# A change to a kernel

A Trainium2 kernel in raw Bass. Each change is traced through the code before it is run; then its result is given, and at the end why.

## The inputs

From the reference program:

~~~python
D_MODEL = 1024
BATCH = 1
SEQ = 256
DEPTH = 2
HEAD_DIM = 64
ROPE_DIM = HEAD_DIM // 4
ROPE_THETA = 500000.0
NORM_EPS = 1e-6
NEG_INF = -1e30
FORCE_SCORE = 1e6
MOBA_HEADS = D_MODEL // (2 * HEAD_DIM)
MOBA_BLOCK = 256
MOBA_TOPK = 3
MOBA_QCHUNK = 32
DIFF_HEADS = D_MODEL // (4 * HEAD_DIM)
DIFF_VDIM = 2 * HEAD_DIM
DIFF_QCHUNK = 128
MOBA_W = MOBA_HEADS * HEAD_DIM
DIFF_QK_W = DIFF_HEADS * 2 * HEAD_DIM
DIFF_V_W = DIFF_HEADS * DIFF_VDIM
EVEN_IN = 3 * MOBA_W + 2 * DIFF_QK_W + DIFF_V_W
EVEN_MIX = MOBA_W + DIFF_V_W
NSA_HEADS = D_MODEL // HEAD_DIM
NSA_GROUP = 4
NSA_KV_HEADS = NSA_HEADS // NSA_GROUP
CMP_BLOCK = 32
CMP_STRIDE = 16
CMP_HIDDEN = 256
SLC_BLOCK = 64
SLC_TOPN = 16
WINDOW = 512
NSA_QCHUNK = 16
NSA_Q_W = NSA_HEADS * HEAD_DIM
NSA_KV_W = NSA_KV_HEADS * HEAD_DIM
ODD_IN = NSA_Q_W + 6 * NSA_KV_W + 3 * NSA_HEADS
ODD_MIX = NSA_Q_W
MOE_GROUPS = 4
MOE_PER_GROUP = 4
MOE_EXPERTS = MOE_GROUPS * MOE_PER_GROUP
MOE_TOPK = 2
MOE_FF = 256
DEPTH_2 = 1
def setup_inputs(seed=0):
    out = dict(first_inputs(seed))
    for name, value in second_inputs(seed + 1).items():
        if name != "x":
            out[name + "_2"] = value
    return out
def setup_inputs(seed=0):
    import zlib
    import numpy as np
    out = dict(_drawn_inputs(seed))
    spreads = {}
    factors = {'norm1_g': 8.0,
     'norm2_g': 3.541,
     'ev_lambda': 8.0,
     'ev_subln_g': 6.379,
     'od_cmp_pos': 5.244,
     'od_cmp_b1': 8.0,
     'od_cmp_b2': 27.39,
     'moe_bg': 6.619,
     'moe_be': 8.0,
     'b_mod_2': 3.979,
     'conv_b_2': 5.006,
     'd_skip_2': 5.72,
     'ssd_norm_w_2': 6.205,
     'forget_b_2': 25.776,
     'b_router_group_2': 18.442,
     'b_router_expert_2': 56.318,
     'ln2_b_2': 2.822}
    for name, (base, spread) in spreads.items():
        noise = np.random.default_rng([zlib.crc32(name.encode()), seed]).standard_normal(out[name].shape)
        drawn = base * np.exp(spread * noise) if base else spread * noise
        out[name] = jnp.asarray(drawn.astype(out[name].dtype))
    for name, factor in factors.items():
        out[name] = (out[name] * factor).astype(out[name].dtype)
    return out
~~~

## The kernel

This version passes the check below. Parts that the changes do not touch are left out, as marked.

~~~python
import math
from contextlib import ExitStack
import numpy as np
import concourse.bass as bass
from concourse import mybir
F32 = mybir.dt.float32
F32R = mybir.dt.float32r
ALU = mybir.AluOpType
ACT = mybir.ActivationFunctionType
AX = mybir.AxisListType
P = 128
T = 256
TT = T // P
D = 1024
C = D // P
HD = 64
HALF_ROPE = 8
SCALE = HD ** -0.5
NEG = -1e30
RMS_EPS = 1e-6
LN_EPS = 1e-5
ALPHA = 2 ** 0.25
LAMBDA_INIT = 0.8 - 0.6 * math.exp(0.0)
NSLOT = 6
SLOT = 4096
NEARLY, NSMALL = 5, 25
# ... lines 27 to 33 stand in the diff
_n = 0
for _name, _k in PHASES:
    TILE[_name] = _n
    _n += _k
NTILES = _n
def tile_of(name, j):
    return TILE["wo_last"] if name == "wo" and j else TILE[name] + j
def mod_tile_of(G, k):
    return MOD_TILE[G] + k
LOADS_PER_TILE = {}
for _n in range(NTILES):
    LOADS_PER_TILE[_n] = 1
for _moe in ("moe0", "moe1"):
    for _n in range(TILE[_moe], TILE[_moe] + 16):
        LOADS_PER_TILE[_n] = 2
for _n in range(TILE["cmp"], TILE["cmp"] + 2):
    LOADS_PER_TILE[_n] = 1
def slot_of(n):
    return (n + 1) % NSLOT
LANDED = {}
_count = [0] * NSLOT
for _n in range(NTILES):
# ... lines 56 to 64 stand in the diff
                ("h2", 4), ("qkv1", 12), ("cmph", 1), ("att1", 48), ("h3", 4),
                ("h4", 4), ("xs", 4), ("btok", 1), ("gated", 4), ("qk2", 4), ("att2", 8),
                ("merged", 4), ("h5", 4)]
_n = 0
for _name, _k in TRANS_STAGES:
    TRANS[_name] = _n
    _n += _k
TRANS_END = {_name: TRANS[_name] + _k for _name, _k in TRANS_STAGES}
PROJ_STAGES = [("evin", 6, 1, 1), ("evout", 2, 0, 1), ("odin", 6, 1, 1), ("odout", 2, 0, 1),
               ("xbc", 4, 1, 1), ("z", 2, 1, 0), ("ssdo", 2, 1, 1),
               ("atto", 2, 0, 1), ("wo", 2, 0, 1)]
PROJ = {}
PROJ_ACT, PROJ_DVE = [], []
for _name, _k, _a, _d in PROJ_STAGES:
    PROJ[_name] = len(PROJ_ACT)
    for _ in range(_k):
        PROJ_ACT.append((PROJ_ACT[-1] if PROJ_ACT else 0) + _a)
        PROJ_DVE.append((PROJ_DVE[-1] if PROJ_DVE else 0) + _d)
QKV_STEP = [1 + (C * _u + C - 1) // 6 for _u in range(6)]
SOFT = {"att0": 0, "att1": 8, "att2": 24}
OTB = {"att0": 0, "att1": 8, "att2": 16}
ACT_ONCE = {_name: _n + 1 for _n, _name in enumerate(
    ["cact_ready", "lam_exp", "kcmp_out", "cscore_exp", "dt_exp", "dt_ln", "alog_exp"])}
NORMS = ["h0", "h1", "h2", "h3", "h4", "h5"]
# ... lines 89 to 106 left out
class Semaphores(dict):
# ... lines 108 to 116 left out
def emit(nc, ctx, p, rope_dram, out):
# ... lines 118 to 207 left out
    def bc(ap, axis, shape):
        return ap.unsqueeze(axis).broadcast_to(shape)
    fold = cols[:, 320:344]
    thin = PT[:].rearrange("p a b -> p (a b)")[:, 0:T]
    THIN = {"h1": 0, "h3": 1, "h4": 2, "h5": 3}
    FOUR_BANKS = {"h0": None, "h2": 4, "h4": 7, "gated": 8}
    def trans_bank(k):
        for name in FOUR_BANKS:
            if TRANS[name] <= k < TRANS_END[name]:
                return B[4 + k - TRANS[name]]
        return B[4 + k % 2]
    def trans_evacuated(eng, k):
        eng.wait_ge(s["tr_act"] if k % 2 == 0 else s["tr_dve"], k // 2 + 1)
    def stage_transposed(eng, name):
        for k in (TRANS_END[name] - 2, TRANS_END[name] - 1):
            if k >= 0:
                trans_evacuated(eng, k)
    def proj_evacuated(eng, m):
        if PROJ_ACT[m]:
            eng.wait_ge(s["proj_act"], PROJ_ACT[m])
        if PROJ_DVE[m]:
            eng.wait_ge(s["proj_dve"], PROJ_DVE[m])
# ... lines 230 to 239 stand in the diff
        at = BETWEEN[name]
        return at.get((j - 1, 1), ()) + at.get((j, 0), ())
    def mod_chunk_steps(name, t):
        if MOD_WORK[name] is None:
            return []
        g, steps = MOD_WORK[name]
        for n in steps:
            if t < n:
                units = range(4 * C * t // n, 4 * C * (t + 1) // n)
                return [(g, k, [a - C * k for a in units if a // C == k]) for k in range(4)
                        if any(a // C == k for a in units)]
            g, t = g + 1, t - n
        return []
    def mod_group_step(name, t, lag):
        if MOD_WORK[name] is None:
            return None
        g, steps = MOD_WORK[name]
        for n in steps:
            t -= n
            if t == lag:
                return g
            g += 1
# ... lines 262 to 265 left out
    def attention_items(stage_name):
# ... lines 267 to 276 left out
        if stage_name in ("att0", "att2"):
            v0 = 1024 if stage_name == "att0" else QKV_COL[2]
            for c in range(4):
                items.append(dict(
                    soft=u, tr=[k, k + 1], kind="plain", q=c, k=4 + c, gate=None, ot=o + c, ot_first=True,
                    pv=pair_pv(pb, [v0 + (2 * c + i) * HD for i in range(2)], o + c, True, True),
                    forget=2 * c if stage_name == "att2" else None, evac=(OT[:, c, :], B[(o + c) % 2][:, 0:T])))
                u, k = u + 1, k + 2
        if stage_name == "att0":
            for h in range(4):
# ... lines 287 to 293 left out
                items.append(dict(
# ... lines 295 to 297 left out
        if stage_name == "att1":
            for c in range(8):
                g, ot = c // 2, o + c
                for b, (kc0, voff) in enumerate(((16, 3072), (20, 3328))):
                    items.append(dict(
# ... lines 303 to 309 left out
                items.append(dict(
                    soft=None, tr=[k, k + 1], kind="cmp", h=2 * c, pv=pv, ot=ot, ot_first=False, gate=None, forget=None,
                    evac=(OT[:, c, :], B[ot % 2][:, 0:T])))
                k += 2
        return items
    ITEMS = {name: attention_items(name) for name in SOFT}
    ALL = [it for name in ("att0", "att1", "att2") for it in ITEMS[name]]
    READER = {it["soft"]: it["tr"][-1] for it in ALL if it["soft"] is not None}
    LAG = {"att0": 2, "att1": 2, "att2": 1}
    BUFFERS = {"att0": 3, "att1": 3, "att2": 2}
    SCORE_OF, SCORE_BEFORE = {}, {}
    _user = {}
    for _name in ("att0", "att1", "att2"):
        for it in ITEMS[_name]:
            if it["soft"] is not None:
                SCORE_OF[it["soft"]] = (it["soft"] - SOFT[_name]) % BUFFERS[_name]
                SCORE_BEFORE[it["soft"]] = _user.get(SCORE_OF[it["soft"]])
                _user[SCORE_OF[it["soft"]]] = it["soft"]
    PREV_PV = {}
    last_on = {}
    for n, it in enumerate(ALL):
        it["pvn"] = n
# ... lines 332 to 339 stand in the diff
                      wide_out_act=16, wide_out_dve=16, wide_summed=4, wide_added=4, slot_summed=1, slot_w_ready=1,
                      comb_parts=1, x_rounded=2, x_low_made=2)
    def past(name, i):
        return WIDE_COUNT[name] * i
    GATHERS = [(0, 0), (0, 1), (0, 2), (0, 3), (0, 4), (1, 0), (0, 5), (1, 1), (0, 6), (1, 2), (0, 7), (1, 3),
               (1, 4), (1, 5), (1, 6), (1, 7)]
    GATHERED = {it: n + 1 for n, it in enumerate(GATHERS)}
    H_NAME = {it: "wide_h_dve" if it[1] % 2 else "wide_h_act" for it in GATHERS}
    H_OUT = {it: n + 1 for par in range(2) for n, it in enumerate([g for g in GATHERS if g[1] % 2 == par])}
    GATHER_BANK = {it: (7 if it[1] % 2 else 4) if it[0] else 5 + it[1] % 2 for it in GATHERS}
    Pm_flat = Pm[:].rearrange("p a b -> p (a b)")
    PT_flat = PT[:].rearrange("p a b -> p (a b)")
    tmp_flat = tmp[:].rearrange("p a b -> p (a b)")
    dts_flat = dts[:].rearrange("p a b c -> p (a b c)")
    mask_rows, w2c_flat = mask384[:], w2c[:].rearrange("p a b c -> p (a b c)")
    NR, NO = 4, 2
    wide_h = [A_flat[:, 512 * c:512 * (c + 1)] for c in range(C)]
    x_low = A_parts_flat[:, 4 * D:6 * D].rearrange("p (a d) -> p a d", a=TT)
    x_low_small = OT_parts_flat[:, 0:2 * D].rearrange("p (a d) -> p a d", a=TT)
    x_high = pb_parts[:, :, 2 * D + T:3 * D + T]
    wide_sel = pb_parts[:, :, D:2 * D]
    wr0_flat = wr0_parts[:].rearrange("p c n -> p (c n)")
# ... lines 362 to 370 left out
    wT_small = [pb_parts[:, r // 4, 2 * D + T * (r % 4):2 * D + T * (r % 4 + 1)] for r in range(2 * NR)]
# ... lines 372 to 379 left out
    out_low_small = [A_parts_flat[:, 512 * r:512 * (r + 1)] for r in range(NR)]
# ... lines 381 to 388 left out
    wT = [pb_parts[:, r // 4, 2 * D + T * (r % 4 + 1):2 * D + T * (r % 4 + 2)] for r in range(2 * NR)]
# ... lines 390 to 394 left out
    out_high = [OT_parts_flat[:, 512 * r:512 * (r + 1)] for r in range(NR)] + [A_parts_flat[:, 3 * D:3 * D + 512]]
    out_low = [pb_parts[:, b // 2, 512 * (b % 2):512 * (b % 2 + 1)] for b in range(NR)] + [
# ... lines 397 to 420 left out
    def evacuate_p(eng, it, k, copy, done):
# ... lines 422 to 424 left out
        rows, width = (NCMP, T) if it["kind"] == "cmp" else (P, 384)
        copy(PT[0:rows, k % 2, 0:width], B[4 + k % 2][0:rows, 0:width]).then_inc(s[done], 1)
    def routing_exp(act, name):
        i = MOE[name]["idx"]
        act.wait_ge(s["route_shifted"], i + 1)
        nc.scalar.activation(rt[:, :, 0:2, :], rt[:, :, 0:2, :], ACT.Exp).then_inc(s["route_exp"], 1)
    def overflows(eng, name):
        i = MOE[name]["idx"]
# ... lines 433 to 436 left out
    def _(sp):
# ... lines 438 to 440 left out
        def load(n, slot, view, src, wait=True):
# ... lines 442 to 446 left out
        def columns(w, n0, col0, tiles):
            for j in range(tiles):
                n = n0 + j
                load(n, slot_of(n), kview(slot_of(n)),
                     w.rearrange("(c p) n -> p c n", p=P)[:, :, col0 + 512 * j:col0 + 512 * (j + 1)])
# ... lines 452 to 487 left out
        def moe_rest(name, wg, wu, wd):
            i, n_end = MOE[name]["idx"], TILE[name] + (48 if name == "moe2" else 24)
# ... lines 490 to 492 left out
            uv = wu.rearrange("e (c p) f -> e p c f", p=P)
            dv = wd.rearrange("e (k p) d -> e p k d", p=P)
            over = overflows(sp, name)
            with sp.If(over > 0):
                sp.wait_ge(tile_used, n_end)
                with sp.Fori(0, 16) as e:
                    sp.wait_ge(s[f"rest_used{i}"], e + 1)
                    for slot, v, n in ((0, gv, C), (1, uv, C), (2, dv, nk)):
                        dst = ring[slot][:, 0:n * v.shape[-1]].rearrange("p (c f) -> p c f", c=n)
                        sp.dma_start(dst, v[bass.ds(e, 1)].rearrange("o p c f -> (o p) c f")).then_inc(
                            s[f"rest_landed{i}"], 16)
                sp.wait_ge(s[f"rest_used{i}"], 17)
        columns(p["ada_w"][0], TILE["mod_a"], 0, 2)
        sp.dma_start(x[:], p["x"].rearrange("b (a q) d -> q (b a) d", q=P)).then_inc(s["x_loaded"], 16)
        columns(p["ada_w"][0], TILE["mod_a"] + 2, 1024, 2)
        columns(p["ev_w_in"][0], TILE["evin"], 0, 6)
        columns(p["ada_w"][0], TILE["mod_b"], 2048, 8)
        columns(p["ev_w_out"][0], TILE["evout"], 0, 2)
        columns(p["ada_w"][1], TILE["mod_h2"], 0, 4)
        moe_small("moe0", p["moe_w_gate"][0], p["moe_w_up"][0], p["moe_w_down"][0])
        moe_rest("moe0", p["moe_w_gate"][0], p["moe_w_up"][0], p["moe_w_down"][0])
        columns(p["od_w_in"][0], TILE["odin"], 0, 5)
        for j in range(2):
# ... lines 516 to 523 stand in the diff
        columns(p["w_in_2"][0], TILE["z"], 0, 2)
        columns(p["w_in_2"][0], TILE["qkv"], 3088, 3)
        columns(p["w_mod_2"][0], TILE["mod_gated"], 2048, 4)
        columns(p["w_ssd_o_2"][0], TILE["ssdo"], 0, 2)
        columns(p["w_in_2"][0], TILE["gates"], 4632, 4)
        n = TILE["atto"]
        load(n, slot_of(n), kview(slot_of(n), D), p["w_att_o_2"][0].rearrange("(c p) n -> p c n", p=P))
        columns(p["w_o_2"][0], TILE["wo"], 0, 1)
        columns(p["w_mod_2"][0], TILE["mod_merged"], 4096, 2)
        columns(p["w_o_2"][0], TILE["wo_last"], 512, 1)
        columns(p["w_mod_2"][0], TILE["mod_last"], 4096 + 1024, 2)
        moe_slices(p["w_gate_2"][0], p["w_up_2"][0], p["w_down_2"][0])
        moe_rest("moe2", p["w_gate_2"][0], p["w_up_2"][0], p["w_down_2"][0])
        for tt in range(TT):
            sp.wait_ge(s["result"], tt + 1)
            sp.dma_start(out.rearrange("b (a p) d -> p (b a) d", p=P)[:, tt, :], x[:, tt, :]).then_inc(s["stored"], 16)
        sp.wait_ge(s["stored"], 32)
    @block.gpsimd
    def _(pool):
        steps = [0]
        def step(ins):
            steps[0] += 1
            ins.then_inc(s["pool_step"], 1)
# ... lines 547 to 618 left out
        for c0, j in ((0, 0), (512, 1), (1024, 2), (2048, 3), (2560, 4)):
            rope(c0, PROJ["odin"] + j)
# ... lines 621 to 656 left out
    def _(act):
# ... lines 658 to 673 left out
        def small_group(j):
# ... lines 675 to 679 left out
            elif j == 2:
# ... lines 681 to 684 left out
            elif j == 3:
# ... lines 686 to 691 left out
            elif j == 4:
# ... lines 693 to 708 left out
        def thin_copied(hname):
            act.wait_ge(s["thin_made"], THIN[hname] + 1)
            a.copy(thin, B[2][:, 0:T]).then_inc(s["thin_out"], 1)
        def mod_out(G):
            n = MOD_TILES[G]
            tile_ready(act, mod_tile_of(G, n - 1))
            a.copy(mod_raw(G)[:, 0:P * n], B[MOD_RAW_BANK[G]][:, 0:P * n]).then_inc(s["mod_raw_out"], 1)
        def gate_rows(g):
# ... lines 717 to 720 left out
            elif g >= 2:
                act.wait_ge(s["proj_dve"], PROJ_DVE[PROJ["evout" if g == 2 else "odout"] + 1])
            a.copy(gate[:, 0:512], B[6][:])
            a.copy(gate[:, 512:1024], B[7][:]).then_inc(s["gate_rows"], 1)
        def modulated(layer, kind):
            shift, scale = 6 * layer + kind, 6 * layer + kind + 1
            def op(j, bank):
                if j < 2:
                    act.wait_ge(s["mod_ready"], 3 * layer + (3 if kind else 1))
# ... lines 730 to 746 left out
        def attention(name):
            items, lag = ITEMS[name], LAG[name]
            for t in range(len(items) + lag + 2):
# ... lines 750 to 753 left out
                G = mod_group_step(name, t, 0)
                if G is not None:
                    mod_out(G)
# ... lines 757 to 771 left out
                if name == "att2" and t < 4:
# ... lines 773 to 780 left out
        def rounded_pairs(name, tt, high):
            act.wait_ge(s["xn_ready"], MOE[name]["before"] + tt + 1)
            a.copy(pair_chunks(high[:, tt, :]), by_pairs(pb[:, tt, 0:D])).then_inc(s["x_rounded"], 1)
        def pairs_copied(name):
            act.wait_ge(s["pairs_made"], MOE[name]["idx"] + 1)
            a.copy(mod_pairs, B[4][:, 0:16]).then_inc(s["pairs_out"], 1)
        def small_act(name):
            i, n0 = MOE[name]["idx"], TILE[name]
# ... lines 789 to 793 left out
            def silu(half):
                for b in range(NR):
# ... lines 796 to 810 left out
            for b in range(NR):
# ... lines 812 to 816 left out
            for q in range(4):
                for b in range(NR):
                    if b == NR - 1:
                        tile_ready(act, n0 + 2 * C + 2 * q + 1)
                    else:
                        act.wait_ge(s["wide_down"], past("wide_down", i) + (NR - 1) * q + b + 1)
                    a.copy(out_high[b], B[b][:]).then_inc(s["wide_out_act"], 1)
            moe_rest_act(name)
        def moe_rest_act(name):
            i = MOE[name]["idx"]
# ... lines 827 to 837 left out
        def wide_act():
# ... lines 839 to 889 left out
            for q in range(4):
                for b in range(NR + 1):
                    if b < NR:
# ... lines 893 to 897 left out
        mod_out(0)
# ... lines 899 to 908 left out
        attention("att0")
        gate_rows(0)
        trans_out("ob", lambda j, bank: a.activation(OT[:, 4 + 2 * j:6 + 2 * j, :], bank[:], ACT.Copy, scale=subc[:, 0:1]))
        trans_out("h1", modulated(0, 3), [0])
        gate_rows(1)
        tile_ready(act, tile_of("evout", 1))
        rounded_pairs("moe0", 0, x_high_small)
        trans_out("h1", modulated(0, 3), [1])
        thin_copied("h1")
        rounded_pairs("moe0", 1, x_high_small)
        pairs_copied("moe0")
        mod_out(3)
        routing_exp(act, "moe0")
        small_act("moe0")
# ... lines 923 to 930 left out
        for j in range(5):
            trans_out("qkv1", to_A, groups=groups_in("odin", j))
            proj_out("odin", j, odd_out)
        act.wait_ge(s["tail_ready"], 1)
        m = PROJ["odin"] + 5
        a.activation(gts[:, 0, :], B[2 * (m % 2)][:, 0:48], ACT.Sigmoid)
        a.activation(gts[:, 1, :], B[2 * (m % 2) + 1][:, 0:48], ACT.Sigmoid).then_inc(s["proj_act"], 1)
        for kv in range(2):
            act.wait_ge(s["hidden_biased"], kv + 1)
            a.activation(cmph[CMP_ROWS[kv], :], cmph[CMP_ROWS[kv], :], GELU).then_inc(s["hidden_done"], 1)
        trans_out("qkv1", to_A, groups=(8, 9, 10, 11))
        trans_out("cmph", lambda j, bank: a.copy(hidT_c, bank[:, 0:248]))
        act.wait_ge(s["kcmp_ready"], 1)
        a.activation(kcmpT[:], B[6][:, 0:60], ACT.Identity, bias=b2k[:, 0:1]).then_inc(s["act_once"], 1)
        act.wait_ge(s["cscore_shifted"], 1)
        a.activation(pc, pc, ACT.Exp).then_inc(s["act_once"], 1)
        attention("att1")
        gate_rows(2)
        trans_out("h3", modulated(1, 3), [0])
        gate_rows(3)
        act.wait_ge(s["proj_dve"], PROJ_DVE[PROJ["odout"] + 1])
        act.dma_start(rowp[:, 0, :], p["final_g"].partition_broadcast(P)).then_inc(s["rows_param"], 16)
        tile_ready(act, tile_of("odout", 1))
        rounded_pairs("moe1", 0, x_high_small)
        trans_out("h3", modulated(1, 3), [1])
# ... lines 956 to 962 stand in the diff
        thin_copied("h4")
        act.wait_ge(s["dt_abs"], 1)
        a.activation(dts[:, 1], dts[:, 1], ACT.Exp).then_inc(s["act_once"], 1)
        act.wait_ge(s["act_once"], ACT_ONCE["dt_exp"])
        a.activation(dts[:, 2], dts[:, 1], ACT.Ln, bias=1.0).then_inc(s["act_once"], 1)
        a.activation(cs[:, 3, 0:16], alog[:], ACT.Exp).then_inc(s["act_once"], 1)
        act.wait_ge(s["xT_padded"], 1)
        for j in range(4):
            proj_out("xbc", j, lambda j, b0, b1: a.copy(
                xT[:, 4 * j:4 * j + 2, 3:259], b0[:].rearrange("p (c t) -> p c t", t=T)))
            for cc in range(4 * j, 4 * j + 4):
                act.wait_ge(s["conv_done"], cc + 1)
                a.activation(xT[:, cc, 3:259], tmp[:, cc % 2, 0:T], ACT.Silu).then_inc(s["conv_act"], 1)
        act.wait_ge(s["cs_ready"], 1)
        a.activation(cs[:, 1, :], B[7][:, 32:64], ACT.Exp)
        a.activation(cs[:, 2, :], B[7][:, 0:32], ACT.Exp)
        a.copy(cs[:, 0, :], B[7][:, 0:32]).then_inc(s["cs_out"], 1)
        act.wait_ge(s["moe_added"], 2)
        def silu_z(j, b0, b1):
            a.activation(gate1[:, 512 * j:512 * j + 512], b0[:], ACT.Silu)
            return a.activation(gate2[:, 512 * j:512 * j + 512], b1[:], ACT.Silu)
        proj_out("z", 0, silu_z)
# ... lines 985 to 1011 left out
        mod_out(7)
# ... lines 1013 to 1019 left out
        attention("att2")
# ... lines 1021 to 1023 left out
        mod_out(8)
# ... lines 1025 to 1031 left out
        mod_out(9)
# ... lines 1033 to 1035 left out
    def _(dve):
# ... lines 1037 to 1090 left out
        def mod_columns(G):
            dve.wait_ge(s["mod_turned"], G + 1)
            if G >= 8:
                kind = 8 + G
                step(v.tensor_tensor(modc[:, kind, :],
                                     B[MOD_TURN_BANK[G]][:, 0:2 * P].rearrange("p (b r) -> p b r", r=32)[:, :, 0],
                                     col("b_mod_2", 8 * (kind - 12), C), ALU.add))
                step(v.tensor_scalar(modc[:, kind, :], modc[:, kind, :], 1.0, None, ALU.add))
                v.memset(mark[:, 1:2], 0.0).then_inc(s["mod_ready"], 1)
                return
            layer, third = G // 3, G % 3
            dst = modc[:, 2 * G:2 * G + 2, :].rearrange("p a b -> p (a b)")
            bias = col("ada_b", 48 * layer + 16 * third, 16) if layer < 2 else col("b_mod_2", 16 * third, 16)
            step(v.tensor_tensor(dst, B[MOD_TURN_BANK[G]][:].rearrange("p (b r) -> p b r", r=32)[:, :, 0], bias, ALU.add))
            if layer < 2:
                if third != 1:
                    kind = 2 * G + (1 if third == 0 else 0)
                    gain = col("norm1_g" if third == 0 else "norm2_g", 8 * layer, C)
                    step(v.scalar_tensor_tensor(modc[:, kind, :], modc[:, kind, :], 1.0, gain, ALU.add, ALU.mult))
            else:
                part = {0: slice(2 * G + 1, 2 * G + 2), 1: slice(2 * G, 2 * G + 1), 2: slice(2 * G, 2 * G + 2)}[third]
                step(v.tensor_scalar(modc[:, part, :], modc[:, part, :], 1.0, None, ALU.add))
            v.memset(mark[:, 1:2], 0.0).then_inc(s["mod_ready"], 1)
        def attention(name, after_first=None):
            items, lag = ITEMS[name], LAG[name]
            for t in range(len(items) + lag + 2):
# ... lines 1117 to 1161 left out
                G = mod_group_step(name, t, 2)
                if G is not None:
                    mod_columns(G)
        def residual(name, gate, j, tt, alpha=None):
            layer = ("evout", "odout", "wo").index(name)
# ... lines 1167 to 1186 left out
        def residual_norm(name, gate, hname, op):
# ... lines 1188 to 1195 left out
            trans_out(hname, op, [0])
            norm_end(xn, x, 1, False, power).then_inc(s["xn_ready"], 1)
            trans_out(hname, op, [1])
# ... lines 1199 to 1204 left out
        def routing(name):
            i = MOE[name]["idx"]
# ... lines 1207 to 1235 left out
            n = MOE[name]["slots"]
# ... lines 1237 to 1248 left out
        def route_weights(name):
            i = MOE[name]["idx"]
# ... lines 1251 to 1265 left out
        def small_experts(name, gate):
            i, n0 = MOE[name]["idx"], TILE[name]
# ... lines 1268 to 1275 left out
                    rows = slice(64 * b, 64 * (b + 1))
                    ins = v.tensor_reduce(slot_w[rows, :], sums[rows, :, b, :], AX.X, ALU.add)
                step(ins)
                v.memset(mark[:, 1:2], 0.0).then_inc(s["slot_w_ready"], 1)
            def hidden(half):
                for b in range(NR):
                    dve.wait_ge(s["wide_silu"], past("wide_silu", i) + NR * half + b + 1)
                    v.scalar_tensor_tensor(rows_small[b], rows_small[b], slot_w[:, NR * half + b:NR * half + b + 1],
                                           B[b][:, 256:512], ALU.mult, ALU.mult).then_inc(s["wide_hid"], 1)
            def turned(half):
                dve.wait_ge(s["wide_turned"], past("wide_turned", i) + 2 * half + 2)
                v.tensor_copy(hidT_small[half][1], B[7][:]).then_inc(s["wide_hid_dve"], 1)
            def low(q):
                for b in range(NR):
                    dve.wait_ge(s["wide_out_act"], past("wide_out_act", i) + NR * q + b + 1)
                    v.tensor_tensor(out_low_small[b], B[b][:], out_high[b].bitcast(F32),
                                    ALU.subtract).then_inc(s["wide_out_dve"], 1)
            def added(j):
                cols_j = slice(512 * j, 512 * (j + 1))
                for tt in range(TT):
                    dve.wait_ge(s["wide_summed"], past("wide_summed", i) + 2 * j + tt + 1)
                    step(v.tensor_tensor(tmp[:, tt, :], B[5 - j + tt][:], gate[:, cols_j], ALU.mult))
                    xs = x[:, tt, cols_j]
# ... lines 1299 to 1305 stand in the diff
                        route_weights(name)
                        comb_split()
                    if it == (0, 7):
                        slot_columns()
                    if it == (1, C - 1):
                        hidden(0)
                    gathered(*it)
            turned(0)
            hidden(1)
            turned(1)
            low(0)
            low(1)
            dve.wait_ge(s["gate_rows"], 2 * i + 2)
            added(0)
            low(2)
            over = overflows(dve, name)
            low(3)
            added(1)
            moe_rest_dve(name, gate, over)
            v.memset(mark[:, 3:4], 0.0).then_inc(s["moe_added"], 1)
        def moe_rest_dve(name, gate, over):
            i, n = MOE[name]["idx"], MOE[name]["slots"]
            large = name == "moe2"
# ... lines 1329 to 1366 left out
        more = dict(count=dts_flat[:, 0:16], over=dts_flat[:, 16:32],
# ... lines 1368 to 1431 left out
        def wide_experts(gate):
# ... lines 1433 to 1440 left out
            mod_columns(9)
# ... lines 1442 to 1466 left out
            def hidden(half):
                for b in range(4):
                    dve.wait_ge(s["wide_silu"], past("wide_silu", 2) + 5 * half + b + 1)
                    dve.wait_ge(s["wide_inputs"], past("wide_inputs", 2) + 8 * half + 4 + b + 1)
                    v.scalar_tensor_tensor(rows_h[b], rows_h[b], slot_w[:, NR * half + b:NR * half + b + 1], B[b][:],
# ... lines 1472 to 1508 left out
            for q in range(4):
# ... lines 1510 to 1512 left out
                for b in range(NR + 1):
# ... lines 1514 to 1527 left out
        for t, (tile, n, col0, bank) in enumerate(COL_TILES):
# ... lines 1529 to 1535 left out
        mod_columns(0)
# ... lines 1537 to 1549 left out
        attention("att0")
# ... lines 1551 to 1564 left out
        residual_norm("evout", gate1, "h1", modulated(0, 3))
        routing("moe0")
        small_experts("moe0", gate2)
# ... lines 1568 to 1583 left out
        for j in range(5):
            trans_out("qkv1", to_A, groups=groups_in("odin", j))
# ... lines 1586 to 1591 left out
            proj_out("odin", j, odd_out)
        v.memset(mark[:, 1:2], 0.0).then_inc(s["proj_dve"], 1)
        dve.wait_ge(s["b1_loaded"], 32)
        tile_ready(dve, TILE["cmp"] + 1)
# ... lines 1596 to 1623 left out
        attention("att1", compressed_softmax)
        residual_norm("odout", gate1, "h3", modulated(1, 3))
        routing("moe1")
        small_experts("moe1", gate2)
# ... lines 1628 to 1725 left out
        mod_columns(7)
# ... lines 1727 to 1737 left out
        attention("att2")
# ... lines 1739 to 1773 left out
        mod_columns(8)
# ... lines 1775 to 1794 left out
    def _(pe):
# ... lines 1796 to 1809 left out
        def token_transposes(name, src, ready, before, col0=0, tiles=range(TT)):
            for tt in tiles:
                pe.wait_ge(s[ready], before + tt + 1)
                if tt and FOUR_BANKS.get(name):
                    pe.wait_ge(s["mod_ready"], FOUR_BANKS[name])
# ... lines 1815 to 1828 left out
        def project(name, tiles, lhs, first=0, turned=None, between=None):
            for j in range(first, tiles):
# ... lines 1831 to 1834 left out
                for tt in range(TT):
# ... lines 1836 to 1841 left out
                    if tt == 0 and name in ("evout", "odout", "wo"):
# ... lines 1843 to 1847 left out
        def mod_tile(G, k, chunks=range(C)):
            if k == 0 and chunks[0] == 0 and G:
                pe.wait_ge(s["mod_raw_out"], G)
            w = landed_tile(mod_tile_of(G, k))
            c0 = C if G >= 6 else 0
            for c in chunks:
                for q in range(4):
                    ins = mm(B[MOD_RAW_BANK[G]][32 * q:32 * (q + 1), k * P:(k + 1) * P],
                             cact[:, c0 + c:c0 + c + 1].broadcast_to([P, 32]), w[:, c, q * P:(q + 1) * P],
                             start=c == 0, stop=c == C - 1)
            if chunks[-1] == C - 1:
                ins.then_inc(tile_used, 1)
        def mod_turn(G):
            pe.wait_ge(s["mod_raw_out"], G + 1)
            if G:
                pe.wait_ge(s["mod_ready"], G)
            for k in range(MOD_TILES[G]):
                ins = nc.tensor.transpose(B[MOD_TURN_BANK[G]][:, k * P:(k + 1) * P],
                                          mod_raw(G)[:, k * P:(k + 1) * P], ident[:])
            ins.then_inc(s["mod_turned"], 1)
        def mod_group(G):
            for k in range(4):
                mod_tile(G, k)
            mod_turn(G)
        def gate_spread(g):
            pe.wait_ge(s["mod_ready"], 10 if g == 5 else 3 * (g // 2) + (3 if g % 2 else 2))
# ... lines 1874 to 1880 left out
        def attention(name):
            items, lag = ITEMS[name], LAG[name]
            for t in range(len(items) + lag + 1):
# ... lines 1884 to 1902 left out
                G = mod_group_step(name, t, 1)
                if G is not None:
                    mod_turn(G)
                for step in mod_chunk_steps(name, t):
                    mod_tile(*step)
# ... lines 1908 to 1916 left out
                if name == "att2" and t < 4:
# ... lines 1918 to 1925 left out
                if 0 <= t - lag < len(items):
                    it = items[t - lag]
                    for i, k in enumerate(it["tr"]):
                        bank = B[4 + k % 2]
                        trans_evacuated(pe, k - 2)
                        if it["kind"] == "cmp":
# ... lines 1932 to 1943 left out
        def thin_products(w, n, hname, tts=(0, 1)):
            if 0 in tts:
                mm(B[2][:, 0:T], zeros[:], bc(ident[:], 1, [P, 2, P]), start=True, stop=True)
            for tt in tts:
                for g in range(2):
                    trans_evacuated(pe, TRANS[hname] + 2 * tt + g)
# ... lines 1950 to 1955 left out
        def thin_folded(bank, n, hname):
            pe.wait_ge(s["thin_out"], THIN[hname] + 1)
# ... lines 1958 to 1960 left out
        def router(i, hname):
            if i == 0:
                pe.wait_ge(s["small_loads"], 16 * NSMALL)
            thin_products(wr[i], 20, hname, (1,))
            thin_folded(B[7], 20, hname).then_inc(s["router_ready"], 1)
# ... lines 1966 to 1979 left out
        def small_experts(name):
            i, n0 = MOE[name]["idx"], TILE[name]
# ... lines 1982 to 1997 left out
                    h_out(half, c - 2)
                for tt in range(TT):
                    for l, part in enumerate((x_high_small, x_low_small)):
                        ins = mm(bank[:], part[:, tt, c * P:(c + 1) * P],
                                 wide_sel[:, tt, 512 * half:512 * (half + 1)], start=tt + l == 0, stop=tt + l == 2)
                ins.then_inc(s["wide_gathered"], 1)
            def slot_sums():
                pe.wait_ge(s["comb_parts"], past("comb_parts", i) + 1)
                h_out(1, 1)
                for r in range(2 * NR):
                    for tt in range(TT):
                        ins = mm(B[7][:, 4 * r:4 * (r + 1)], wide_sel[:, tt, P * r:P * (r + 1)],
                                 comb_parts[:, tt, :, 2 * r:2 * (r + 1)], start=tt == 0, stop=tt == TT - 1)
                ins.then_inc(s["slot_summed"], 1)
            def inputs(half, k, quad):
                n = n0 + C * half + 2 * k + quad
                pe.wait_ge(landed[slot_of(n)], LANDED[n])
                w = ring[slot_of(n)][:].rearrange("p (e g r f) -> p e g r f", e=4, g=2, r=2)
                for r in range(2):
                    c = 2 * k + r
                    h_out(half, c)
                    for pair in range(2):
# ... lines 2020 to 2027 stand in the diff
                                     w[:, 2 * pair + odd, :, r, :], start=c == 0, stop=c == C - 1)
                        if r and pair:
                            ins.then_inc(tile_used, 1)
                        elif c == C - 1:
                            ins.then_inc(s["wide_inputs"], 1)
            def weights(b):
                if b >= 2:
                    pe.wait_ge(s["wT_out"], past("wT_out", i) + b - 1)
                for j in range(2):
                    for tt in range(TT):
                        ins = nc.tensor.transpose(
                            B[5 + b % 2][:, T * j + P * tt:T * j + P * (tt + 1)],
                            wide_sel[:, tt, P * (2 * b + j):P * (2 * b + j + 1)].bitcast(F32), ident[:])
                ins.then_inc(s["wT_ready"], 1)
            def turn(half):
                if half == 0:
                    h_out(1, C - 2)
                    h_out(1, C - 1)
                else:
                    pe.wait_ge(s["wide_hid_act"], past("wide_hid_act", i) + 1)
                    pe.wait_ge(s["wide_hid_dve"], past("wide_hid_dve", i) + 1)
                pe.wait_ge(s["wide_hid"], past("wide_hid", i) + NR * (half + 1))
                for k in range(2):
                    for r in range(NR):
# ... lines 2052 to 2054 left out
            def down(q, k):
# ... lines 2056 to 2062 left out
                for r in range(NR):
                    if k == 0 and q == 0:
                        pe.wait_ge(s["wide_hid"], past("wide_hid", i) + NR + r + 1)
                    elif k == 0:
                        pe.wait_ge(s["wide_out_dve"], past("wide_out_dve", i) + NR * (q - 1) + r + 1)
                    for b in range(2):
                        slot = P * r + 64 * b
                        ins = mm(B[r][64 * b:64 * (b + 1), :], hidT_small[half][k][:, slot:slot + 64],
                                 w[:, 2 * r + b, :], start=k == 0, stop=k == 1)
                    if r == NR - 1:
                        ins.then_inc(tile_used, 1)
                    elif k:
                        ins.then_inc(s["wide_down"], 1)
            def scatter(q):
                j, half = q // 2, q % 2
                if q == 0:
                    pe.wait_ge(s["wT_out"], past("wT_out", i) + 4)
                for tt in range(TT):
                    if q == 2 and tt:
                        pe.wait_ge(s["wide_added"], past("wide_added", i) + 1)
                    for r in range(NR):
                        for l, part in enumerate((out_high, out_low_small)):
                            if tt == 0:
                                pe.wait_ge(s["wide_out_dve" if l else "wide_out_act"],
                                           past("wide_out_act", i) + NR * q + r + 1)
                            ins = mm(B[5 - j + tt][:], wT_small[NR * half + r][:, P * tt:P * (tt + 1)], part[r],
# ... lines 2089 to 2103 stand in the diff
                    if k < C // 2 - 1:
                        gather(0, 2 * k + 2 + quad)
                    inputs(0, k, quad)
                    if k:
                        gather(1, 2 * (k - 1) + quad)
                    if (k, quad) == (2, 0):
                        slot_sums()
            for c in (C - 2, C - 1):
                gather(1, c)
            for n in range(C):
                inputs(1, n // 2, n % 2)
                if n < NR:
                    weights(n)
                if n == NR:
                    turn(0)
            down(0, 0)
            turn(1)
            down(0, 1)
            for q in range(1, 4):
                down(q, 0)
                scatter(q - 1)
                down(q, 1)
            scatter(3)
            moe_rest_pe(name)
        def moe_rest_pe(name):
            i, large = MOE[name]["idx"], name == "moe2"
# ... lines 2130 to 2167 left out
        def wide_experts():
# ... lines 2169 to 2189 left out
            def slot_sums():
                pe.wait_ge(s["comb_parts"], past("comb_parts", 2) + 1)
                pe.wait_ge(s["more_h_dve"], C // 2)
                for r in range(2 * NR):
# ... lines 2194 to 2205 left out
            def inputs(p, k, quad):
# ... lines 2207 to 2212 left out
                for r in range(2):
# ... lines 2214 to 2216 left out
                    for pair in range(2):
# ... lines 2218 to 2221 left out
                        elif c == 0 and b == NR - 1:
                            pe.wait_ge(s["mod_ready"], 10)
# ... lines 2224 to 2275 left out
            def down(q, k):
# ... lines 2277 to 2282 left out
                for r in range(NR):
# ... lines 2284 to 2298 left out
                if k % 2:
# ... lines 2300 to 2302 left out
                    elif k == 1:
# ... lines 2304 to 2310 left out
            def scatter(q):
# ... lines 2312 to 2316 left out
                for tt in range(TT):
                    if q == 2:
                        pe.wait_ge(s["wide_added"], past("wide_added", 2) + tt + 1)
                    for r in range(NR + 1):
                        turned = (wT[NR * half + r] if r < NR else wT_more[half])[:, P * tt:P * (tt + 1)]
                        for i, part in enumerate((out_high, out_low)):
                            if tt == 0:
                                pe.wait_ge(s["wide_out_dve" if i else "wide_out_act"], past("wide_out_act", 2) + 5 * q + r + 1)
                            ins = mm(B[5 + tt][:], turned, part[r], start=half + r + i == 0,
                                     stop=half == 1 and r + i == NR + 1)
# ... lines 2327 to 2330 left out
            for k in range(2):
                mod_tile(9, k)
# ... lines 2333 to 2335 left out
            mod_turn(9)
# ... lines 2337 to 2379 left out
        mod_tile(0, 0)
# ... lines 2381 to 2383 left out
        mod_tile(0, 1)
        mod_tile(0, 2)
# ... lines 2386 to 2388 left out
        mod_tile(0, 3)
        mod_turn(0)
# ... lines 2391 to 2397 left out
        attention("att0")
# ... lines 2399 to 2412 left out
        pe.wait_ge(s["mod_ready"], 3)
        project("evout", 2, OT, 1)
        token_transposes("h1", xn, "xn_ready", 2, tiles=[0])
        gate_spread(1)
        pe.wait_ge(s["small_loads"], 16 * NSMALL)
        thin_products(wr[0], 20, "h1", (0,))
        token_transposes("h1", xn, "xn_ready", 2, tiles=[1])
        pe.wait_ge(s["gate_rows"], 2)
        small_experts("moe0")
# ... lines 2422 to 2426 left out
        project("odin", 5, hT, turned="h2", between=qkv_group)
        m = PROJ["odin"] + 5
# ... lines 2429 to 2434 left out
        proj_evacuated(pe, PROJ["odin"] + 4)
        pe.wait_ge(s["blocks_ready"], 2)
        w_cmp = []
        for kv in range(2):
            n = TILE["cmp"] + kv
# ... lines 2440 to 2449 left out
        proj_evacuated(pe, PROJ["odin"] + 5)
# ... lines 2451 to 2454 left out
        def hT4(kv, k):
            return hidT_c[:, 124 * k + 64 * kv:124 * k + 64 * kv + 60].rearrange("p (g n) -> p g n", g=4)
        for k in range(2):
            ins = mm(B[6][:, 0:60], w2c[:, k, 0:2, :].rearrange("p e d -> p (e d)"),
                     hT4(0, k).rearrange("p g n -> p (g n)"), start=k == 0, stop=k == 1)
        ins.then_inc(s["kcmp_ready"], 1)
        for g in range(4):
            for k in range(2):
                ins = mm(B[7][0:NCMP, g * HD:(g + 1) * HD], hT4(1, k)[:, g, :], w2c[:, k, 2, :],
                         start=k == 0, stop=k == 1)
        ins.then_inc(s["vcmp_ready"], 1)
        pe.wait_ge(s["act_once"], ACT_ONCE["kcmp_out"])
        pe.wait_ge(s["vcmp_out"], 1)
        for tt in range(TT):
            for h in range(16):
                rows = slice((h % 2) * HD, (h % 2 + 1) * HD)
                slot = 8 * tt + h // 2
                ins = mm(B[6 + h % 2][:, slot * NCMP:(slot + 1) * NCMP],
                         A[rows, h // 2, tt * P:(tt + 1) * P], kcmpT[rows, (h // 4) * NCMP:(h // 4 + 1) * NCMP],
                         start=True, stop=True)
        ins.then_inc(s["cscore_ready"], 1)
        pe.wait_ge(s["cscore_out"], 1)
# ... lines 2477 to 2483 stand in the diff
        thin_products(wr[1], 20, "h3", (0,))
        token_transposes("h3", xn, "xn_ready", 6, tiles=[1])
        pe.wait_ge(s["gate_rows"], 4)
        small_experts("moe1")
        pe.wait_ge(s["moe_added"], 2)
        token_transposes("h4", xn, "xn_ready", 8)
        thin_products(wdf, 24, "h4")
        for j in range(4):
            m = PROJ["xbc"] + j
            w = landed_tile(TILE["xbc"] + j)
            if j >= 2:
                bank_pair_free(m)
            for a in range(4):
                for c in range(C):
                    ins = mm(B[2 * (m % 2) + a // 2][:, (a % 2) * T:(a % 2 + 1) * T], w[:, c, a * P:(a + 1) * P],
                             hT[:, c, :], start=c == 0, stop=c == C - 1)
            ins.then_inc(tile_used, 1)
            if j == 0:
                thin_folded(B[6], 24, "h4").then_inc(s["dt_ready"], 1)
        pe.wait_ge(s["a_ready"], 1)
        for tt in range(TT):
            mm(B[7][:, 16 * tt:16 * tt + 16], tri, dts[:, 4, tt, 0:16], start=True, stop=True)
# ... lines 2506 to 2583 left out
        attention("att2")
# ... lines 2585 to 2601 left out
        for k in range(2):
            mod_tile(8, k)
        project("wo", 2, OT, 1)
        mod_turn(8)
        token_transposes("h5", xn, "xn_ready", 10, tiles=[0])
        pe.wait_ge(s["mod_ready"], 9)
# ... lines 2608 to 2610 left out
_NAMES = ("x c norm1_g norm2_g final_g ada_w ada_b ev_w_in ev_w_out ev_lambda ev_subln_g od_w_in od_w_out "
          "od_cmp_pos od_cmp_w1 od_cmp_b1 od_cmp_w2 od_cmp_b2 moe_wg moe_bg moe_we moe_be moe_w_gate moe_w_up "
          "moe_w_down c_2 w_mod_2 b_mod_2 w_in_2 conv_w_2 conv_b_2 dt_bias_2 a_log_2 d_skip_2 ssd_norm_w_2 "
# ... lines 2614 to 2637 left out
~~~

## The check

Each version is built for the chip and then run in the instruction-level simulator with its race detector on. The run must end, and the outputs must be finite and agree with the reference within bounds. A version can fail by a data race, a semaphore race, a deadlock, NaN or inf, wrong values, a read of memory that it has not written, or a refusal by the build. The simulator fills memory that was never written with NaN and refuses most reads of bytes that still belong to an earlier tile. The race detector takes semaphore waits and drains, with what follows from them, as order. Queue order serves between TensorE's matmuls and transposes, except in the row-tile case below; on another engine it does not order a compute instruction's write after an earlier compute instruction's read, whatever the distance. It also counts as data races, when nothing orders them, two engines on one PSUM bank and 32-partition quadrant, reads included; two matmuls from different row tiles of one tiling mode into one bank and quadrant; and two Pool instructions in which different Q7 cores both read or both write the same 16 partitions, the cores being counted from each operand's start partition. A wait on an engine's compute instruction covers its earlier compute instructions. Most reads of SBUF or PSUM bytes last written under another tensor's name are refused, padding included.

## Change 1, to the kernel above

~~~diff
--- before.py
+++ after.py
@@ -27,7 +27,7 @@
 NCMP = (T - 32) // 16 + 1
 GELU = ACT.Gelu_apprx_tanh
 PHASES = [("mod_a", 4), ("evin", 6), ("mod_b", 8), ("evout", 2), ("mod_h2", 4), ("moe0", 24),
-          ("odin", 5), ("cmp", 2), ("mod_c", 8), ("odout", 2), ("mod_h4", 4), ("moe1", 24),
+          ("odin", 5), ("cmp", 2), ("mod_c", 12), ("odout", 2), ("moe1", 24),
           ("xbc", 4), ("z", 2), ("qkv", 3), ("mod_gated", 4), ("ssdo", 2), ("gates", 4), ("atto", 1),
           ("wo", 1), ("mod_merged", 2), ("wo_last", 1), ("mod_last", 2), ("moe2", 48)]
 TILE = {}
@@ -56,9 +56,9 @@
     _count[slot_of(_n)] += 16 * LOADS_PER_TILE[_n]
     LANDED[_n] = _count[slot_of(_n)]
 MOD_TILE = [TILE["mod_a"], TILE["mod_b"], TILE["mod_b"] + 4, TILE["mod_h2"], TILE["mod_c"], TILE["mod_c"] + 4,
-            TILE["mod_h4"], TILE["mod_gated"], TILE["mod_merged"], TILE["mod_last"]]
+            TILE["mod_c"] + 8, TILE["mod_gated"], TILE["mod_merged"], TILE["mod_last"]]
 MOD_TILES = [4] * 8 + [2, 2]
-MOD_RAW_BANK = [2, 2, 2, 3, 2, 2, 3, 7, 7, 3]
+MOD_RAW_BANK = [2, 2, 2, 3, 2, 2, 2, 7, 7, 3]
 MOD_TURN_BANK = [3, 3, 3, 3, 3, 3, 3, 6, 6, 3]
 TRANS = {}
 TRANS_STAGES = [("h0", 4), ("qk0", 8), ("att0", 12), ("ob", 2), ("h1", 4),
@@ -230,10 +230,10 @@
     def tile_ready(eng, n):
         eng.wait_ge(tile_used, n + 1)
     def mod_raw(G):
-        if G in (3, 6, 7, 8, 9):
+        if G in (3, 7, 8, 9):
             return Pm[:].rearrange("p a b -> p (a b)")[:, 0:512]
         return hT[:, 2 * (G % 2):2 * (G % 2) + 2, :].rearrange("p a t -> p (a t)")
-    MOD_WORK = {"att0": (1, (4, 4)), "att1": (4, (12, 12)), "att2": None}
+    MOD_WORK = {"att0": (1, (4, 4)), "att1": (4, (8, 8, 8)), "att2": None}
     BETWEEN = {"evin": {(2, 0): (0, 1), (2, 1): (2, 3), (4, 0): (4,), (4, 1): (5,), (5, 1): (6, 7)},
                "odin": {(2, 0): (0, 1), (2, 1): (2, 3), (3, 0): (4, 5), (3, 1): (6, 7)}}
     def groups_in(name, j):
@@ -332,8 +332,8 @@
         for k in it["tr"]:
             PREV_PV[k] = last_on.get(k % 2)
             last_on[k % 2] = n
-    MOE = {"moe0": dict(idx=0, slots=64, hname="h1", before=2, mod=3),
-           "moe1": dict(idx=1, slots=64, hname="h3", before=6, mod=6),
+    MOE = {"moe0": dict(idx=0, slots=64, hname="h1", before=2),
+           "moe1": dict(idx=1, slots=64, hname="h3", before=6),
            "moe2": dict(idx=2, slots=64, hname="h5", before=10)}
     WIDE_COUNT = dict(wide_gathered=16, wide_h_act=8, wide_h_dve=8, wide_inputs=4, wide_silu=8, wide_hid=8,
                       wide_turned=4, wide_hid_act=2, wide_hid_dve=2, wT_ready=4, wT_out=4, wide_down=12,
@@ -516,8 +516,8 @@
             n = TILE["cmp"] + j
             load(n, slot_of(n), kview(slot_of(n), 256), p["od_cmp_w1"][0, j].rearrange("(r p) f -> p r f", p=P))
         columns(p["ada_w"][1], TILE["mod_c"], 2048, 8)
+        columns(p["w_mod_2"][0], TILE["mod_c"] + 8, 0, 4)
         columns(p["od_w_out"][0], TILE["odout"], 0, 2)
-        columns(p["w_mod_2"][0], TILE["mod_h4"], 0, 4)
         moe_small("moe1", p["moe_w_gate"][1], p["moe_w_up"][1], p["moe_w_down"][1])
         moe_rest("moe1", p["moe_w_gate"][1], p["moe_w_up"][1], p["moe_w_down"][1])
         columns(p["w_in_2"][0], TILE["xbc"], 1024, 4)
@@ -956,7 +956,6 @@
         thin_copied("h3")
         rounded_pairs("moe1", 1, x_high_small)
         pairs_copied("moe1")
-        mod_out(6)
         routing_exp(act, "moe1")
         small_act("moe1")
         trans_out("h4", modulated(2, 0))
@@ -1299,7 +1298,8 @@
                     v.tensor_tensor(xs, xs, tmp[:, tt, :], ALU.add).then_inc(s["wide_added"], 1)
                     dve.wait_ge(s["wide_added"], past("wide_added", i) + 2 * j + tt + 1)
                     step(v.bn_stats(stats[:, tt, j, :], xs))
-            mod_columns(MOE[name]["mod"])
+            if name == "moe0":
+                mod_columns(3)
             for it in GATHERS:
                 if it[1] % 2:
                     if it == (0, 3):
@@ -2020,8 +2020,8 @@
                         b = 2 * quad + pair
                         if half and c == 0:
                             pe.wait_ge(s["wide_hid"], past("wide_hid", i) + b + 1)
-                        elif c == 0 and b == NR - 1:
-                            pe.wait_ge(s["mod_ready"], MOE[name]["mod"] + 1)
+                        elif c == 0 and b == NR - 1 and name == "moe0":
+                            pe.wait_ge(s["mod_ready"], 4)
                         for odd in range(2):
                             slot = P * b + 64 * odd
                             ins = mm(B[b][64 * odd:64 * (odd + 1), :], wide_h[c][:, slot:slot + 64],
@@ -2089,15 +2089,16 @@
                                      start=half + r + l == 0, stop=half == 1 and r + l == NR)
                     if half:
                         ins.then_inc(s["wide_summed"], 1)
-            G = MOE[name]["mod"]
             router(i, MOE[name]["hname"])
             pairs(i)
-            for k in range(3):
-                mod_tile(G, k)
+            for k in range(3 if name == "moe0" else 0):
+                mod_tile(3, k)
             places(i)
-            mod_tile(G, 3)
+            if name == "moe0":
+                mod_tile(3, 3)
             gather(0, 0)
-            mod_turn(G)
+            if name == "moe0":
+                mod_turn(3)
             gather(0, 1)
             for k in range(C // 2):
                 for quad in range(2):
@@ -2477,7 +2478,7 @@
         attention("att1")
         gate_spread(2)
         pe.wait_ge(s["ot_out"], 16)
-        pe.wait_ge(s["mod_ready"], 6)
+        pe.wait_ge(s["mod_ready"], 7)
         project("odout", 2, OT)
         token_transposes("h3", xn, "xn_ready", 6, tiles=[0])
         gate_spread(3)
~~~

### Trace

1. Hunks in order.
   - PHASES: `mod_c` 8 to 12, `mod_h4` dropped.
   - `MOD_TILE[6]` = `TILE["mod_c"] + 8`; raw bank of G=6 goes 3 to 2; turn bank stays 3.
   - `mod_raw(6)` moves from `Pm` to `hT[:, 0:2, :]`.
   - `MOD_WORK["att1"]` becomes (4, (8, 8, 8)).
   - `MOE` loses `mod`.
   - SP loads `w_mod_2` columns before `od_w_out`.
   - ACT loses `mod_out(6)` in moe1; DVE `mod_columns` and the PE mod tiles, turn and `mod_ready` wait stay only for moe0, with constants 3 and 4.
   - PE waits `mod_ready` 7 instead of 6 before `odout`.

2. Tile numbering. Let M = `TILE["mod_c"]`. Before: mod_c M..M+7, odout M+8..M+9, mod_h4 M+10..M+13, moe1 at M+14. After: mod_c M..M+11, odout M+12..M+13, moe1 again at M+14. NTILES and the moe1 numbers with two loads each are unchanged. SP issues 8 + 4 + 2 tiles in number order, so the `LANDED` counts per slot agree. PE consumes G=4, 5, 6 (M..M+11), then `odout`, and each tile gives one `tile_used`, so the count stays equal to n+1. `tile_ready(act, tile_of("odout", 1))` needs M+14, reached by odout's last tile. No off-by-four arises.

3. Loop bounds. Does the third group finish inside the att1 loops? There are 8 × 3 = 24 items, lag 2. PE runs t = 0..26, ACT and DVE t = 0..27. `mod_group_step` with lag 0 hits t = 8, 16, 24 (G 4, 5, 6); lag 1 gives 9, 17, 25; lag 2 gives 10, 18, 26. All lie in range.

4. Chunks. n = 8 gives 32/8 = 4 units a step. t=0: units 0..3, k=0, chunks 0..3. t=1: chunks 4..7, which increments `tile_used`. t=7: units 28..31, k=3, chunks 4..7. t=8: G=5 from unit 0. t=23: G=6, k=3, last chunks. Each accumulation starts at c=0 and stops at c=7. Within a tile one quadrant's column range of bank 2 finishes only after 8 chunks, with the other quadrants interleaved. For k>0 a start clears the bits of earlier columns that are already complete, so their data stays. The Trainium skill's page on PSUM says that a first matmul clears bits, not data.

5. Bank 2 reuse. `mod_tile(5, 0)` at t=8 waits `mod_raw_out` >= 5, and ACT's `mod_out(4)` at its t=8 waits for tile M+3, finished by PE at t=7. G=6 at t=16 waits 6, given by ACT at t=16 after tile M+7. No cycle: ACT needs only PE's t-1 mod work there, and PE's scores at step t stand ahead of its mod work. The same relation held at t=12.

6. Bank 3. `mod_turn(5)` at t=17 waits `mod_raw_out` 6 and `mod_ready` 5, which DVE gives at t=10. `mod_turn(6)` at t=25 waits 7 and 6; DVE gave 6 at t=18. Might scores live in bank 3? The passing version already turned G=4 there at t=13, mid-attention, and bank 2 was in use throughout. The score code itself is left out; the printed banks are B[0]/B[1] for OT and B[4]/B[5] for transposes.

7. `hT[:, 0:2]` is written twice. ACT's `mod_out(4)` writes at t=8 and PE turns it at t=9. ACT's `mod_out(6)` at t=24 waits `tile_ready` of M+11, which PE increments at t=23 after that turn; the wait covers earlier PE instructions, so the write after read is ordered. `hT[:, 2:4]` is now written at t=16 instead of 24, and `[0:2]` at 8 instead of 12. Does att1 use `hT` otherwise? The printed operands of att1 and of the compressed scores before it include A, `kcmpT`, `pc`, PT and OT; some attention lines are left out. After att1, h3 evacuation into `hT` follows PE transposes queued behind `mod_turn(6)`, so its read is covered.

8. `odout` writes banks 0..3. Bank 3 is read by DVE `mod_columns(6)` and bank 2 by ACT `mod_out(6)`. `pe.wait_ge(s["mod_ready"], 7)` covers DVE directly and ACT through PE's `mod_raw_out` 7 wait. `gate_spread(2)` before it feeds B[6]/B[7], read by `gate_rows`, and waits only 5. The wait cannot hang: DVE increments at t=26 within its loop, on a turn PE issued earlier.

9. Values. G=6: layer 2, third 0; bias `b_mod_2` 0..15, dst `modc[:, 12:14]`, plus one on kind 13. `cact` offset is C for G >= 6. Is that half written by att1? Its writer is left out, but there is one `cact_ready` mark, first in the list and before `lam_exp`. Consumers `modulated(2, 0)` and `FOUR_BANKS["h4"]` need 7, already met. G=7 needs `mod_raw_out` 7, met.

10. Removed waits, PE in moe1. The `mod_ready` wait at c=0, b=3 guarded bank 3. Who else read it last? The DVE residual of `odout`, which precedes `xn_ready`, awaited by the h3 transposes. `inputs(0, 0, 0)` has already passed `h_out(0, 1)`, a DVE increment inside `small_experts`. Closed. Bank 4 of `gather(1, 0)` follows h_out on ACT's (0, 0), issued after `pairs_copied`.

11. Removed waits, DVE. `mod_turned` 7 had placed DVE after `places`. Its first action is now `gathered(0, 1)`; `route_weights` comes at (0, 3), after that gather wait. PE's gathers follow `places`, so the order survives.

12. Removed waits, ACT. `mod_out(6)` had held `routing_exp` behind `places`. Now the in-place Exp on `rt[:, :, 0:2, :]` is gated by `route_shifted` alone. Could PE `places` or later DVE routing lines read those two rows? Those lines are left out. The named semaphore is meant as the hand-over of exactly these rows, and `route_exp` hands them back. Nothing printed shows a conflicting reader. This is a remaining exposure. Later `small_act` evacuations wait on gathers, behind `places`.

13. Weighing. Counts, slots, banks and waits agree in every printed place, and no fault is found. The riskiest new access is ACT's `mod_out(6)` overwriting `hT[:, 0:2]` and bank 3's last read before `odout`; the M+11 `tile_ready` wait closes the first and the `mod_ready` 7 wait the second. A race on `rt` or on unseen use of `hT` is the residual doubt. The forecast is a pass.

Verdict before the run: it passes the check (chance of passing: 82 in 100).

### Result

The version passed the check.

## Why change 1 passed

A near version failed with a data race:

~~~text
PsumBankConflict: PSUM bank conflict (core 0): PE WRITE(bank3) and the earlier DVE READ(bank3) both use PSUM bank 3, partitions 0-31, and nothing orders them: the earlier instruction is DVE instruction #560 and engine PE is only synchronized with DVE instructions through #559.
Prior Instruction I-3185 : DVE TensorTensor wait:S[mod_turned]>=7 out=[dt.float32@modc_set+96:[[144, 128], [1, 16]]] in=[dt.float32@bank3_set:[[512, 128], [32, 16]], dt.float32@cols_set+128:[[384, 128], [1, 16]]] op=AluOpType.add  update:S[dve_step]++1
[cut]
~~~

From that version to this one:

~~~diff
--- before.py
+++ after.py
@@ -2479,5 +2479,5 @@
         gate_spread(2)
         pe.wait_ge(s["ot_out"], 16)
-        pe.wait_ge(s["mod_ready"], 6)
+        pe.wait_ge(s["mod_ready"], 7)
         project("odout", 2, OT)
         token_transposes("h3", xn, "xn_ready", 6, tiles=[0])
~~~

The riskiest move brings group 6 into `attention("att1")`. Its turn writes bank 3 just before `project("odout", 2, OT)` fills the banks. The last reader of bank 3 is then DVE's `mod_columns(6)`, the add on `B[MOD_TURN_BANK[G]]`. The line that keeps it ordered is `pe.wait_ge(s["mod_ready"], 7)`: each `mod_columns` gives one increment, so 7 means that groups 0 to 6 have been read, and 6 covers only groups 0 to 5.

With 6, the near version failed. Its message names a DVE TensorTensor with `wait:S[mod_turned]>=7` and output `modc_set+96`, and 96 is 12 × 8, the first column of `modc[:, 12:14]`. That is group 6's bias add. DVE was ordered only through #559, one instruction short. The PE writer is cut from the message; likely it is an `odout` matmul. The two versions differ only in 6 against 7.

The rule that any access pair of two engines on one bank and quadrant needs an order comes from the message and the check's text; the Trainium skill's page on PSUM says the same of the chip, where such an overlap raises an error and can return wrong data. Bank 2, read by ACT's `mod_out(6)`, is covered by the `mod_raw_out` wait of 7 inside `mod_turn(6)`.

The trace in hindsight. The forecast was right. Step 8 decided it: it names DVE's `mod_columns(6)` as bank 3's reader before `odout` and closes it with `mod_ready` 7, exactly the line whose absence failed. Recounting gives 24 items, groups done at t = 8, 16 and 24, turns at 9, 17 and 25, columns at 10, 18 and 26, and `tile_used` M+14 after `odout`. Steps 6, 7, 9 and 12 rested partly on left-out lines (scores in bank 3, other use of `hT`, the writer of `cact`, readers of `rt`). The pass settles those doubts for the simulator only; the chip was not run.

To carry over. When a PSUM group is moved to just before another user of its bank, recount that user's wait so that it includes the moved group's last read on the other engine, not only the groups it covered before.
